# A change to a kernel

A Trainium2 kernel in Tile. Each change is traced through the code before it is run; then its result is given, and at the end why.

## The inputs

From the reference program:

~~~python
D_MODEL = 1024
BATCH = 1
SEQ = 256
DEPTH = 2
N_MIXERS = 2
N_META = 16
D_FF = 2816
CONV_WIDTH = 3
HEAD_DIM = 64
V_DIM = 2 * HEAD_DIM
N_HEADS = D_MODEL // (2 * HEAD_DIM)
ROT_DIM = HEAD_DIM // 4
ROPE_THETA = 500000.0
Q_BLOCK = 128
FRONT_PAD = Q_BLOCK - N_META
N_CONV_LAYERS = (DEPTH + N_MIXERS - 1) // N_MIXERS
N_ATTN_LAYERS = DEPTH // N_MIXERS
NORM_EPS = 1e-6
SUBLN_EPS = 1e-5
NEG_INF = -1e30
DEPTH_2 = 1
HEAD_DIM_2 = 128
DSA_HEADS = 4
MOBA_HEADS = 4
IDX_HEADS = 8
IDX_DIM = 64
DSA_TOPK_MAX = 256
MOBA_BLOCK = 256
MOBA_TOPK = 3
D_FF_2 = -(-8 * D_MODEL // 768) * 256
ROPE_THETA_2 = 10000.0
EPS = 1e-6
NEG = -1e30
DSA_Q_BLOCK = 128
MOBA_Q_BLOCK = 32
DSA_W = DSA_HEADS * HEAD_DIM_2
MOBA_W = MOBA_HEADS * HEAD_DIM_2
IN_SIZES = (DSA_W, DSA_W, DSA_W, IDX_HEADS * IDX_DIM, IDX_DIM, IDX_HEADS,
            MOBA_W, MOBA_W, MOBA_W, D_MODEL, D_MODEL)
IN_W = sum(IN_SIZES)
N_MOD = 6
_drawn_inputs = setup_inputs
def setup_inputs(seed=0):
    out = dict(first_inputs(seed))
    for name, value in second_inputs(seed + 1).items():
        if name != "x":
            out[name + "_2"] = value
    return out
def setup_inputs(seed=0):
    import zlib
    import numpy as np
    out = dict(_drawn_inputs(seed))
    spreads = {}
    factors = {'attn_subln_g': 4.648,
     'ln_ffn2': 3.121,
     'b_mod_2': 3.16,
     'g_mix_norm_2': 8.0,
     'g_ffn_norm_2': 6.875,
     'g_q_dsa_2': 8.0,
     'g_k_dsa_2': 8.0,
     'g_q_moba_2': 8.0,
     'g_k_moba_2': 8.0}
    for name, (base, spread) in spreads.items():
        noise = np.random.default_rng([zlib.crc32(name.encode()), seed]).standard_normal(out[name].shape)
        drawn = base * np.exp(spread * noise) if base else spread * noise
        out[name] = __import__('jax').numpy.asarray(drawn.astype(out[name].dtype))
    for name, factor in factors.items():
        out[name] = (out[name] * factor).astype(out[name].dtype)
    return out
~~~

## The kernel

This version passes the check below. Parts that the changes do not touch are left out, as marked.

~~~python
import math
from contextlib import ExitStack
import numpy as np
import concourse.bass as bass
import concourse.tile as tile
from concourse import mybir
from concourse._compat import with_exitstack
F32 = mybir.dt.float32
F32R = mybir.dt.float32r
BF = mybir.dt.bfloat16
AF = mybir.ActivationFunctionType
ALU = mybir.AluOpType
AX = mybir.AxisListType
D = 1024
DT = D // 128
SEQ = 256
META = 16
TOK = SEQ + META
DFF = 2816
FT = DFF // 128
HEADS = 8
EPS = 1e-6
SUB_EPS = 1e-5
LAMBDA_INIT = 0.8 - 0.6 * math.exp(-0.3 * 1)
NEG = -1e30
TAKEN = -3e38
TOPK = 64
IDX_SCALE = (8 ** -0.5) * (64 ** -0.5)
LOOK = 3
RAW = 4
COLS = {}
# ... lines 32 to 38 left out
NCOLS = _n
def a_order(kind):
    ncols, kts, first = A_STAGES[kind]
    tiles = []
    c = 0
    g = first
    while c < ncols:
        n = min(g, ncols - c)
        kt = kts[c % len(kts)]
        tiles += [(c + i, k) for k in range(kt) for i in range(n)]
        c += n
        g = 1
    return tiles
def a_depth(kind, c):
    kts = A_STAGES[kind][1]
    return kts[c % len(kts)]
A_STAGES = {
# ... lines 56 to 65 left out
SEQUENCE = [
# ... lines 67 to 70 left out
B_UNITS = 14
def stage_units(kind):
    if kind == "b2":
        return B_UNITS + 1
    return len(a_order(kind)) // 16
STD_UNITS = sum(stage_units(k) for k, _ in SEQUENCE) - 1
@with_exitstack
def block_kernel(ctx, tc, a, out):
    nc = tc.nc
    V, S, G, P = nc.vector, nc.scalar, nc.gpsimd, nc.tensor
    const = ctx.enter_context(tc.tile_pool(name="const", bufs=1))
    wp = ctx.enter_context(tc.tile_pool(name="wp", bufs=LOOK + 1))
    big = ctx.enter_context(tc.tile_pool(name="big", bufs=1))
    sc = ctx.enter_context(tc.tile_pool(name="sc", bufs=2))
    sm = ctx.enter_context(tc.tile_pool(name="sm", bufs=4))
    pp = ctx.enter_context(tc.tile_pool(name="pp", bufs=8, space=bass.MemoryType.PSUM))
    ctx.enter_context(tc.manual_schedule())
    def bank(name="bank"):
        return pp.tile([128, 512], F32, tag="ps", name=name)
    cols = const.tile([128, NCOLS], F32, name="cols")
    ident = const.tile([128, 128], F32, name="ident")
    identb = const.tile([128, 128], BF, name="identb")
    ones = const.tile([128, 1], F32, name="ones")
    half = const.tile([128, 4], F32, name="half")
    tri = const.tile([128, 128], F32, name="tri")
    trib = const.tile([128, 128], BF, name="trib")
    h = const.tile([128, DT, TOK], F32, name="h")
    modT = const.tile([128, 48], F32, name="modT")
    lamc = const.tile([128, 1], F32, name="lamc")
    post = const.tile([128, 2, 3, DT], F32, name="post")
    def col(name, j=0, n=1):
        o = COLS[name][0]
        return cols[:, o + j:o + j + n]
# ... lines 104 to 109 left out
    for kind, _ in SEQUENCE:
# ... lines 111 to 123 left out
    whi, wlo = {}, {}
    macc = {}
    csil = const.tile([128, DT], F32, name="csil")
    def push_dma(to=None):
        while st["dma"] < len(loads) and st["dma"] < st["use"] + RAW:
            i = st["dma"]
            kind, _, src = loads[i]
            r = wp.tile([128, 2048], F32, tag="raw", name="raw", bufs=RAW)
# ... lines 132 to 144 left out
    seq = [0]
    def later(d, fn):
        seq[0] += 1
        pending.append((st["slot"] + d, seq[0], fn))
    def mod_finish(j):
        acc = macc.pop(j)
        def go():
            p = bank("pmod")
            for i in range(2):
                P.transpose(p[:, i * 128:(i + 1) * 128], acc[:, 0, i * 128:(i + 1) * 128], ident)
            for i in range(2):
                S.activation(p[:, i * 128:(i + 1) * 128], p[:, i * 128:(i + 1) * 128], AF.Copy,
                             accum_out=modT[:, 2 * j + i:2 * j + i + 1])
            G.tensor_tensor(modT[:, 2 * j:2 * j + 2], modT[:, 2 * j:2 * j + 2], col("bmod", 2 * j, 2), op=ALU.add)
        G.tensor_tensor(acc[:, 0], acc[:, 0], acc[:, 1], op=ALU.add)
        later(24, go)
    def low():
        if st["lo"] is not None:
            f, st["lo"] = st["lo"], None
            f()
    def advance():
        del raws[st["use"]]
        st["use"] += 1
        st["part"] = 0
        push_dma()
    def split_part(limit):
# ... lines 171 to 173 left out
        kind, uu, _ = loads[st["use"]]
# ... lines 175 to 178 left out
        if kind == "m":
            if part == 0:
                macc[uu] = sc.tile([128, 2, 256], F32, tag="macc", name="macc")
# ... lines 182 to 195 left out
        if part == 0:
            whi[uu] = wp.tile([128, 2048], F32R, tag="whi", name="whi")
            wlo[uu] = wp.tile([128, 2048], F32R, tag="wlo", name="wlo")
# ... lines 199 to 203 left out
        def go():
            V.tensor_tensor(lo[:, s], r[:, s], hi[:, s], op=ALU.subtract)
            if last:
                advance()
# ... lines 208 to 211 left out
    def pump(limit):
        while split_part(limit):
            pass
    def slot(quiet=False):
        st["slot"] += 1
        g = st["slot"]
        due = sorted(p for p in pending if p[0] <= g)
        for p in due:
            pending.remove(p)
            p[2]()
        if quiet or g % 4:
            return
        uu, off = divmod(g, 16)
        nxt = loads[st["use"]] if st["use"] < len(loads) else None
        if off in (4, 12):
            if not (nxt and nxt[0] == "m"):
                split_part(uu + LOOK)
        elif nxt and (nxt[0] == "m" or nxt[1] < uu + LOOK):
            split_part(uu + LOOK)
    def flush():
        while pending:
            pending.sort()
            pending.pop(0)[2]()
    def ready(uu):
        while st["use"] < len(loads) and (loads[st["use"]][0] == "m" or loads[st["use"]][1] <= uu):
            if loads[st["use"]][0] == "m" and uu in whi:
                break
            split_part(uu)
    def mm3(p, wh, wl, xh, xl, first, last):
        P.matmul(p, lhsT=wh, rhs=xh, start=first, stop=False)
        P.matmul(p, lhsT=wh, rhs=xl, start=False, stop=False)
        P.matmul(p, lhsT=wl, rhs=xh, start=False, stop=last)
    def stage_a(si, xh, xl, n_of, done, tail=None):
        kind, _ = SEQUENCE[si]
# ... lines 246 to 248 left out
        for i, (c, k) in enumerate(order):
            kt = a_depth(kind, c)
            uu, j = base + i // 16, i % 16
            if j == 0:
                ready(uu)
            if k == 0:
                ps[c] = bank("col")
            h_, l_, n = n_of(c, k, xh, xl)
            s = slice(j * 128, (j + 1) * 128)
            mm3(ps[c][:, :n], whi[uu][:, s], wlo[uu][:, s], h_, l_, k == 0, k == kt - 1)
            if j == 15:
                del whi[uu], wlo[uu]
            if k == kt - 1:
                done(c, ps.pop(c))
            if tail is not None and i == len(order) - 4:
                tail()
            slot(quiet=tail is not None and i >= len(order) - 3)
    OFFS = {TOK: ((0, 0, 16), (16, 16, 128), (144, 144, 128)), SEQ: ((0, 0, 128), (128, 128, 128))}
    def col_sums(p, t, T, first, last):
        for j, (o, _, _) in enumerate(OFFS[T]):
            P.matmul(p[:, j:j + 1], lhsT=t[:, o:o + 128], rhs=ones, start=first and j == 0,
                     stop=last and j == len(OFFS[T]) - 1, skip_group_check=True)
    def stat_fin(p, T, scale, eps):
        n = len(OFFS[T])
        v = sm.tile([128, 4], F32, tag="stv", name="stv")
        V.tensor_scalar(v[:, :n], p[:, :n], scale, eps, op0=ALU.mult, op1=ALU.add)
        r = sm.tile([128, 4], F32, tag="str", name="str")
        G.tensor_tensor(r[:, :n], v[:, :n], half[:, :n], op=ALU.pow)
        return r
    def stat_cols(parts, T, scale, eps):
        p = bank("pst")
        for i, t in enumerate(parts):
            col_sums(p, t, T, i == 0, i == len(parts) - 1)
        return stat_fin(p, T, scale, eps)
    def stat_bcast(r, T):
        p = bank("pbc")
        for j, (_, d, _) in enumerate(OFFS[T]):
            P.transpose(p[:, d:d + 128], r[:, j:j + 1].to_broadcast([128, 128]), ident)
        return p
    def split_xk(xh, xl, hv, k, gname):
        S.activation(xh[:, k], hv[:, k], AF.Copy, scale=col(gname, k))
        V.scalar_tensor_tensor(xl[:, k], hv[:, k], col(gname, k), xh[:, k], op0=ALU.mult, op1=ALU.subtract)
    def square_into(acc, hv, k, T, eng):
        if k == 0:
            S.activation(acc[:, :T], hv[:, 0], AF.Square)
        else:
            q = sc.tile([128, TOK], F32, tag="sq", name="sq", bufs=3)
            S.activation(q[:, :T], hv[:, k], AF.Square)
            eng.tensor_tensor(acc[:, :T], acc[:, :T], q[:, :T], op=ALU.add)
    def new_acc():
        return sc.tile([128, TOK], F32, tag="acc", name="acc")
    def postnorm_evac(T, pcol):
        fg = big.tile([128, DT, T], F32, tag="fg", name="fg")
        acc = new_acc()
        X = {}
        def done(c, p):
            if c == 0:
                S.activation(acc[:, :T], p[:, :T], AF.Square)
            else:
                q = sc.tile([128, TOK], F32, tag="sq", name="sq", bufs=3)
                S.activation(q[:, :T], p[:, :T], AF.Square)
                if c == DT - 1:
                    X["q"] = q
                    V.tensor_scalar(fg[:, c], p[:, :T], pcol(c), None, op0=ALU.mult)
                    return
                later(2, lambda: V.tensor_tensor(acc[:, :T], acc[:, :T], q[:, :T], op=ALU.add))
            S.activation(fg[:, c], p[:, :T], AF.Copy, scale=pcol(c))
        def tail():
            X["p"] = bank("pst")
            col_sums(X["p"], acc, T, True, False)
        def finish(hv, gname, need_r2=False):
            flush()
            col_sums(X["p"], X["q"], T, False, True)
            r = stat_fin(X["p"], T, 1.0 / D, EPS)
            pb = stat_bcast(r, T)
            rs = sc.tile([128, TOK], F32, tag="rs", name="rs", bufs=1)
            V.tensor_tensor(fg[:, 0], fg[:, 0], pb[:, :T], op=ALU.mult)
            S.activation(rs[:, :T], pb[:, :T], AF.Copy)
            xh = big.tile([128, DT, T], F32R, tag="xh", name="xh") if gname else None
            xl = big.tile([128, DT, T], F32R, tag="xl", name="xl") if gname else None
            nd = 3
            for k in range(nd, DT):
                G.tensor_tensor(fg[:, k], fg[:, k], rs[:, :T], op=ALU.mult)
            a2 = new_acc() if gname else None
            sq = []
            def hi(k):
                if gname:
                    S.activation(xh[:, k], hv[:, k], AF.Copy, scale=col(gname, k))
            def lo(k):
                if gname:
                    V.scalar_tensor_tensor(xl[:, k], hv[:, k], col(gname, k), xh[:, k], op0=ALU.mult,
                                           op1=ALU.subtract)
            def square(k):
                if gname:
                    square_into(a2, hv, k, T, G)
                else:
                    q = sc.tile([128, TOK], F32, tag="sq", name="sq", bufs=3)
                    S.activation(q[:, :T], hv[:, k], AF.Square)
                    col_sums(X["p2"], q, T, k == 0, k == DT - 1)
            if not gname:
                X["p2"] = bank("pst")
            for k in range(DT):
                if 0 < k < nd:
                    V.tensor_tensor(fg[:, k], fg[:, k], rs[:, :T], op=ALU.mult)
                V.tensor_tensor(hv[:, k], hv[:, k], fg[:, k], op=ALU.add)
                hi(k)
                if k >= 1:
                    lo(k - 1)
                    if k >= 2:
                        square(k - 2)
            lo(DT - 1)
            square(DT - 2)
            square(DT - 1)
            if not gname:
                return X["p2"]
            return xh, xl, deferred(a2, T, need_r2)
        return done, tail, finish
    def deferred(acc, T, need_r2=False):
        R = {}
        def go():
            R["col"] = stat_cols([acc], T, 1.0 / D, EPS)
        def go2():
            p = stat_bcast(R["col"], T)
            b = sc.tile([128, TOK], F32, tag="rb", name="rb", bufs=1)
            S.activation(b[:, :T], p[:, :T], AF.Copy)
            R["b"] = b
            if need_r2:
                b2 = sc.tile([128, TOK], F32, tag="rb2", name="rb2", bufs=1)
                V.tensor_tensor(b2[:, :T], b[:, :T], b[:, :T], op=ALU.mult)
                R["b2"] = b2
        later(24, go)
        later(29, go2)
        return R
    def plain(T):
        return lambda c, k, xh, xl: (xh[:, k], xl[:, k], T)
    def split_out(dh, dl, z, scale=None):
        if scale is None:
            S.activation(dh, z, AF.Copy)
            V.tensor_tensor(dl, z, dh, op=ALU.subtract)
        else:
            S.activation(dh, z, AF.Copy, scale=scale)
            V.scalar_tensor_tensor(dl, z, scale, dh, op0=ALU.mult, op1=ALU.subtract)
    def ffn(si, xh, xl, T, R, done2, tail2=None):
        with tc.tile_pool(name="ffn", bufs=1) as fp:
            ah = fp.tile([128, FT, TOK], F32R, name="ah")
            al = fp.tile([128, FT, TOK], F32R, name="al")
            ffn_body(si, xh, xl, T, R, done2, tail2, ah, al)
    def ffn_body(si, xh, xl, T, R, done2, tail2, ah, al):
        keep = {}
        def done(c, p):
# ... lines 399 to 403 left out
            s = sc.tile([128, TOK], F32, tag="sg", name="sg")
            u_ = sc.tile([128, TOK], F32, tag="us", name="us")
            if R is not None:
                g_ = sc.tile([128, TOK], F32, tag="gs", name="gs")
                V.tensor_tensor(g_[:, :T], pg[:, :T], R["b"][:, :T], op=ALU.mult)
                S.activation(s[:, :T], g_[:, :T], AF.Silu)
                V.tensor_tensor(u_[:, :T], pu[:, :T], R["b"][:, :T], op=ALU.mult)
            else:
                S.activation(s[:, :T], pg[:, :T], AF.Silu)
            def e1():
                V.tensor_tensor(u_[:, :T], s[:, :T], u_[:, :T] if R is not None else pu[:, :T], op=ALU.mult)
                S.activation(ah[:, m, :T], u_[:, :T], AF.Copy)
            def e2():
                V.tensor_tensor(al[:, m, :T], u_[:, :T], ah[:, m, :T], op=ALU.subtract)
            later(2, e1)
            later(5, e2)
        stage_a(si, xh, xl, plain(T), done)
        stage_a(si + 1, ah, al, lambda c, k, xh_, xl_: (xh_[:, k, :T], xl_[:, k, :T], T), done2, tail2)
    push_dma()
    G.memset(half, -0.5)
    G.memset(ones, 1.0)
    S.activation(csil, col("c", 0, DT), AF.Silu)
    nc.gpsimd.dma_start(ident, a["ident"])
    nc.gpsimd.dma_start(tri, a["tri"])
    xh = big.tile([128, DT, TOK], F32R, tag="xh", name="xh")
    xl = big.tile([128, DT, TOK], F32R, tag="xl", name="xl")
    for k in range(DT):
        split_xk(xh, xl, h, k, "f100")
        if k < 4:
            split_part(0)
    a0 = new_acc()
    for k in range(DT):
        square_into(a0, h, k, TOK, G)
        if k % 2:
            split_part(1)
    R = deferred(a0, TOK)
    G.tensor_copy(identb, ident)
    G.tensor_copy(trib, tri)
    for l in range(2):
        for i, p_ in enumerate(("f1", "mx", "f2")):
            G.tensor_scalar(post[:, l, i], col(f"{p_}{l}1", 0, DT), 1.0 if p_ == "mx" else 0.5, None, op0=ALU.mult)
    def pcol(l, i):
        return lambda c: post[:, l, i, c:c + 1]
    done, tail, finish = postnorm_evac(TOK, pcol(0, 0))
    ffn(0, xh, xl, TOK, R, done, tail)
    xh, xl, R = finish(h, "mx00", need_r2=True)
    mp = ctx.enter_context(ExitStack())
    mx = mp.enter_context(tc.tile_pool(name="conv", bufs=1))
    z2 = mx.tile([128, 2, DT, TOK], F32R, name="z2")
    zh, zl = z2[:, 0], z2[:, 1]
    keep = {}
    def conv_done(c, p):
# ... lines 456 to 460 left out
        t = sc.tile([128, TOK], F32, tag="gs", name="cv")
        uu_ = sc.tile([128, TOK], F32, tag="us", name="uu")
        y = sc.tile([128, TOK], F32, tag="sg", name="yy")
        b = sc.tile([128, TOK], F32, tag="pn", name="bb", bufs=3)
        V.tensor_tensor(t, pc_[:, :TOK], R["b2"], op=ALU.mult)
        V.tensor_tensor(uu_, px_[:, :TOK], t, op=ALU.mult)
        S.activation(y, uu_, AF.Copy, scale=col("cw2", m))
        V.tensor_tensor(b, pb_[:, :TOK], R["b"], op=ALU.mult)
        later(2, lambda: conv2(m, y, uu_, b))
    def conv2(m, y, uu_, b):
        V.scalar_tensor_tensor(y[:, 1:], uu_[:, :TOK - 1], col("cw1", m), y[:, 1:], op0=ALU.mult, op1=ALU.add)
        V.scalar_tensor_tensor(y[:, 2:], uu_[:, :TOK - 2], col("cw0", m), y[:, 2:], op0=ALU.mult, op1=ALU.add)
        V.tensor_tensor(y, b, y, op=ALU.mult)
        S.activation(zh[:, m], y, AF.Copy)
        later(2, lambda: V.tensor_tensor(zl[:, m], y, zh[:, m], op=ALU.subtract))
# ... lines 476 to 479 left out
    xh, xl, R = finish(h, "f200")
    done, tail, finish = postnorm_evac(TOK, pcol(0, 2))
    ffn(4, xh, xl, TOK, R, done, tail)
    xh, xl, R = finish(h, "f110")
    done, tail, finish = postnorm_evac(TOK, pcol(1, 0))
    ffn(6, xh, xl, TOK, R, done, tail)
    xh, xl, R = finish(h, "mx10")
    mp = ctx.enter_context(ExitStack())
    mx = mp.enter_context(tc.tile_pool(name="attn", bufs=1))
    at2 = mp.enter_context(tc.tile_pool(name="attn2", bufs=2))
    tabs = mx.tile([128, 6, TOK], F32, name="tabs")
    rot, rr = tabs[:, 0:2], tabs[:, 2:6]
    nc.gpsimd.dma_start(rot, a["rot"])
    lrow = mx.tile([128, 256], F32, name="lrow")
    nc.gpsimd.dma_start(lrow, bass.AP(tensor=a["lam"].tensor, offset=a["lam"].offset, ap=[[0, 128], [1, 256]]))
    subg = const.tile([128, 1], F32, name="subg")
    z3 = mx.tile([128, 2, DT, SEQ], F32R, name="z3")
    zh, zl = z3[:, 0], z3[:, 1]
    def attn_consts():
        t = at2.tile([128, 64], F32, tag="l64", name="l64")
        l2 = sm.tile([128, 4], F32, tag="l2", name="l2")
# ... lines 501 to 508 left out
        for i in range(2):
            V.tensor_tensor(rr[:, i], rot[:, i], R["b"], op=ALU.mult)
            V.tensor_scalar(rr[:, 2 + i], rr[:, i], 0.125, None, op0=ALU.mult)
    later(30, attn_consts)
    SHUF = [(i + 8) if i < 8 else (i - 8) if i < 16 else i for i in range(32)]
    def head(hd, pq, pk, pv):
        X = {}
        def rope(p, lo, hi, ti, name):
            n = hi - lo
            s = sc.tile([128, TOK], F32, tag="sg", name="rs")
            V.stream_shuffle(s[:, :n], p[:, :n], SHUF)
            t = at2.tile([128, TOK], F32, tag=name, name=name)
            V.tensor_tensor(t[:, :n], p[:, :n], rr[:, ti, lo:hi], op=ALU.mult)
            V.tensor_tensor(s[:, :n], s[:, :n], rr[:, ti + 1, lo:hi], op=ALU.mult)
            V.tensor_tensor(t[:, :n], t[:, :n], s[:, :n], op=ALU.add)
            return t
        def s_q():
            X["q"] = rope(pq, META, TOK, 2, "aq")
        def s_k():
            X["k"] = rope(pk, 0, TOK, 0, "ak")
        def s_v():
            vr = sc.tile([128, TOK], F32, tag="gs", name="vr")
            S.activation(vr, pv[:, :TOK], AF.Copy)
            X["vr"] = vr
        def s_vt():
            p = bank("pvt")
            for j, (o, _, _) in enumerate(OFFS[TOK]):
                P.transpose(p[:, j * 128:(j + 1) * 128], X["vr"][:, o:o + 128], ident)
            vt = at2.tile([128, 3, 128], F32, tag="vt", name="vt")
            S.activation(vt[:16, 0], p[:16, 0:128], AF.Copy, scale=R["col"][:16, 0:1])
            for j in (1, 2):
                S.activation(vt[:, j], p[:, j * 128:(j + 1) * 128], AF.Copy, scale=R["col"][:, j:j + 1])
            X["vt"] = vt
        def score(p, o, c, qt):
            nk = META + 128 * (qt + 1)
            P.matmul(p[:, o:o + nk], lhsT=X["q"][64 * c:64 * c + 64, qt * 128:(qt + 1) * 128],
                     rhs=X["k"][64 * c:64 * c + 64, 0:nk], start=True, stop=False)
            P.matmul(p[:, o + nk - 128:o + nk], lhsT=identb, rhs=trib, start=False, stop=True)
        def s_sc(c):
            p = bank("psc")
            score(p, 0, c, 0)
            score(p, 144, c, 1)
            if c == 0:
                X["mx"] = sm.tile([128, 4], F32, tag="mx", name="mx")
                X["sum"] = sm.tile([128, 4], F32, tag="sum", name="sum")
                X["e"] = at2.tile([128, 2, 144 + 272], F32, tag="ee", name="ee")
            for qt, s in ((0, slice(0, 144)), (1, slice(144, 416))):
                j = 2 * qt + c
                V.tensor_reduce(X["mx"][:, j:j + 1], p[:, s], axis=AX.X, op=ALU.max, negate=True)
                S.activation(X["e"][:, c, s], p[:, s], AF.Exp, bias=X["mx"][:, j:j + 1],
                             accum_out=X["sum"][:, j:j + 1])
        def s_a():
            r = sm.tile([128, 4], F32, tag="rcp", name="rcp")
            V.reciprocal(r, X["sum"])
            rl = sm.tile([128, 2], F32, tag="rcl", name="rcl")
            V.tensor_scalar(rl, r[:, 1:4:2], lamc, None, op0=ALU.mult)
            e = X["e"]
            for qt, s in ((0, slice(0, 144)), (1, slice(144, 416))):
                V.tensor_scalar(e[:, 1, s], e[:, 1, s], rl[:, qt:qt + 1], None, op0=ALU.mult)
                V.scalar_tensor_tensor(e[:, 0, s], e[:, 0, s], r[:, 2 * qt:2 * qt + 1], e[:, 1, s],
                                       op0=ALU.mult, op1=ALU.add)
        def s_at():
            e = X["e"]
            pm, pk_ = bank("patm"), bank("patk")
            P.transpose(pm[:, 0:128], e[:, 0, 0:128], ident)
            P.transpose(pm[:, 128:256], e[:, 0, 144:272], ident)
            P.transpose(pk_[:, 0:128], e[:, 0, 16:144], ident)
            P.transpose(pk_[:, 128:256], e[:, 0, 160:288], ident)
            P.transpose(pk_[:, 256:384], e[:, 0, 288:416], ident)
            am = at2.tile([16, 256], F32, tag="am", name="am")
            at = at2.tile([128, 384], F32, tag="at", name="at")
            S.activation(am, pm[:16, 0:256], AF.Copy)
            S.activation(at, pk_[:, 0:384], AF.Copy)
            X["am"], X["at"] = am, at
        def s_pv():
            am, at, vt = X["am"], X["at"], X["vt"]
            p = bank("ppv")
            P.matmul(p[:, 0:128], lhsT=am[:, 0:128], rhs=vt[:16, 0], start=True, stop=False)
            P.matmul(p[:, 0:128], lhsT=at[:, 0:128], rhs=vt[:, 1], start=False, stop=True)
            P.matmul(p[:, 128:256], lhsT=am[:, 128:256], rhs=vt[:16, 0], start=True, stop=False)
            P.matmul(p[:, 128:256], lhsT=at[:, 128:256], rhs=vt[:, 1], start=False, stop=False)
            P.matmul(p[:, 128:256], lhsT=at[:, 256:384], rhs=vt[:, 2], start=False, stop=True)
            q = sc.tile([128, TOK], F32, tag="sq", name="sq", bufs=3)
            ss = sm.tile([128, 2], F32, tag="ss", name="ss")
            for j in range(2):
                S.activation(q[:, 0:128], p[:, j * 128:(j + 1) * 128], AF.Square, accum_out=ss[:, j:j + 1])
            v_ = sm.tile([128, 2], F32, tag="ssv", name="ssv")
            V.tensor_scalar(v_, ss, 1.0 / 128, SUB_EPS, op0=ALU.mult, op1=ALU.add)
            r = sm.tile([128, 2], F32, tag="ssr", name="ssr")
            G.tensor_tensor(r, v_, half[:, 0:2], op=ALU.pow)
            o = at2.tile([128, 256], F32, tag="os", name="os")
            for j in range(2):
                S.activation(o[:, j * 128:(j + 1) * 128], p[:, j * 128:(j + 1) * 128], AF.Copy,
                             scale=r[:, j:j + 1])
            X["o"] = o
        def s_ot():
            p = bank("pot")
            for j in range(2):
                P.transpose(p[:, j * 128:(j + 1) * 128], X["o"][:, j * 128:(j + 1) * 128], ident)
            split_out(zh[:, hd], zl[:, hd], p[:, :256], scale=subg)
        for d, f in ((1, s_v), (1, s_q), (1, s_k), (6, s_vt), (10, lambda: s_sc(0)), (12, lambda: s_sc(1)),
                     (20, s_a), (26, s_at), (33, s_pv), (41, s_ot)):
            later(d, f)
    keep2 = {}
    def qkv_done(c, p):
        keep2[c] = p
        hd = c // 3
        if c % 3 == 2:
            head(hd, *(keep2.pop(3 * hd + i) for i in range(3)))
    def qkv_n(c, k, xh_, xl_):
        if c % 3 == 0:
            return xh_[:, k, META:], xl_[:, k, META:], SEQ
        return xh_[:, k], xl_[:, k], TOK
    stage_a(8, xh, xl, qkv_n, qkv_done)
# ... lines 623 to 626 left out
    xh, xl, R = finish(hx, "f210")
# ... lines 628 to 630 left out
    def mod(i, k=0, n=1):
        return modT[:, 8 * i + k:8 * i + k + n]
    gsc = const.tile([128, 2, DT], F32, name="gsc")
    for i, (m, g) in enumerate(((1, "gm"), (4, "gf"))):
        V.scalar_tensor_tensor(gsc[:, i], mod(m, 0, DT), 1.0, col(g, 0, DT), op0=ALU.add, op1=ALU.mult)
    def modnorm(i, pst):
        r = stat_fin(pst, SEQ, 1.0 / D, EPS)
        pb = stat_bcast(r, SEQ)
        rs = sc.tile([128, TOK], F32, tag="rs", name="rs", bufs=1)
        xh = big.tile([128, DT, SEQ], F32R, tag="xh", name="xh")
        xl = big.tile([128, DT, SEQ], F32R, tag="xl", name="xl")
        t = big.tile([128, DT, SEQ], F32, tag="fg", name="xn")
        V.tensor_tensor(t[:, 0], hx[:, 0], pb[:, :SEQ], op=ALU.mult)
        S.activation(rs[:, :SEQ], pb[:, :SEQ], AF.Copy)
        for k in range(3, DT):
            G.tensor_tensor(t[:, k], hx[:, k], rs[:, :SEQ], op=ALU.mult)
        def lo(k):
            V.tensor_tensor(xl[:, k], t[:, k], xh[:, k], op=ALU.subtract)
        for k in range(DT):
            if 0 < k < 3:
                V.tensor_tensor(t[:, k], hx[:, k], rs[:, :SEQ], op=ALU.mult)
            V.tensor_scalar(t[:, k], t[:, k], gsc[:, i, k:k + 1], mod(3 * i, k), op0=ALU.mult, op1=ALU.add)
            S.activation(xh[:, k], t[:, k], AF.Copy)
            if k:
                lo(k - 1)
        lo(DT - 1)
        return xh, xl
    xh, xl = modnorm(0, pst2)
    mp = ctx.enter_context(ExitStack())
    mx = mp.enter_context(tc.tile_pool(name="b2", bufs=1))
    sp = ctx.enter_context(ExitStack())
    at2 = sp.enter_context(tc.tile_pool(name="b2s", bufs=2))
    pre = mx.tile([128, 8, 128], F32, tag="bra", name="pre")
    rot2 = pre[:, 0:4].rearrange("p (f c) d -> p f c d", f=2)
    grow = pre[:, 4:8]
    roti = mx.tile([128, 2, 2, 64], F32, name="roti")
    kiT = mx.tile([128, SEQ], F32, name="kiT")
    wi = mx.tile([128, 2, 8], F32, name="wi")
    nc.gpsimd.dma_start(rot2, a["rot2"])
    nc.gpsimd.dma_start(roti, a["roti"])
    nc.gpsimd.dma_start(grow, a["grow"])
    rg = big.tile([128, 4, 2, 2, 128], F32, tag="fg", name="rg")
    def b_consts():
        for i in range(4):
            if i in (0, 2):
                V.tensor_scalar(grow[:, i], grow[:, i], 128 ** -0.5, None, op0=ALU.mult)
            for c in range(2):
                V.tensor_tensor(rg[:, i, 0, c], rot2[:, 0, c], grow[:, i], op=ALU.mult)
                for hf in range(2):
                    V.tensor_tensor(rg[:, i, 1, c, 64 * hf:64 * hf + 64], rot2[:, 1, c, 64 * hf:64 * hf + 64],
                                    grow[:, i, 64 * (1 - hf):64 * (2 - hf)], op=ALU.mult)
    later(20, b_consts)
    qiT = mx.tile([128, 4, SEQ], F32, name="qiT")
    msk = mx.tile([128, 2, 256], BF, name="msk")
    o2 = mx.tile([128, 2, 8, SEQ], F32R, name="o2")
    oh, ol = o2[:, 0], o2[:, 1]
    def idx_rope(dst, src, nh, c):
        n = nh * 64
        ck = roti[:, 0, c][:, None, :].to_broadcast([128, nh, 64])
        t = sc.tile([128, 256], F32, tag="gs", name="it")
        V.tensor_tensor(t[:, :n].rearrange("p (h d) -> p h d", d=64), src.rearrange("p (h d) -> p h d", d=64), ck,
                        op=ALU.mult)
        s4 = src.rearrange("p (h f d) -> p h f d", f=2, d=32)
        t2 = sc.tile([128, 256], F32, tag="us", name="it2")
        d4 = t2[:, :n].rearrange("p (h f d) -> p h f d", f=2, d=32)
        for f in range(2):
            sk = roti[:, 1, c, 32 * f:32 * f + 32][:, None, :].to_broadcast([128, nh, 32])
            V.tensor_tensor(d4[:, :, f], s4[:, :, 1 - f], sk, op=ALU.mult)
        V.tensor_tensor(dst, t[:, :n], t2[:, :n], op=ALU.add)
    def qi_done(uq, c, p):
        t = at2.tile([128, 256], F32, tag="os", name="qr")
        idx_rope(t, p[:, 0:256], 4, c)
        def tr():
            q = bank("pqi")
            for j in range(2):
                P.transpose(q[:, j * 128:(j + 1) * 128], t[:, j * 128:(j + 1) * 128], ident)
            S.activation(qiT[:, 2 * uq:2 * uq + 2, c * 128:(c + 1) * 128],
                         q[:, 0:256].rearrange("p (j t) -> p j t", j=2), AF.Copy)
        later(6, tr)
    def ki_done(c, p):
        t = sc.tile([128, 2, 64], F32, tag="pn", name="kr", bufs=3)
        idx_rope(t[:, 0], p[:, 0:64], 1, c)
        V.tensor_scalar(wi[:, c], p[:, 64:72], IDX_SCALE, None, op0=ALU.mult)
        G.tensor_copy(t[:, 1], t[:, 0])
        def tr():
            q = bank("pki")
            P.transpose(q[:, 0:128], t.rearrange("p a d -> p (a d)"), ident)
            S.activation(kiT[:, c * 128:(c + 1) * 128], q[:, 0:128], AF.Copy)
        later(6, tr)
        later(12 + 6 * c, lambda: idx_scores(c))
    accs = {}
    def idx_scores(c):
        n = 128 * (c + 1)
        acc = sc.tile([128, TOK], F32, tag=("rb", "rb2")[c], name="iacc", bufs=1)
        accs[c] = acc
        def pair(j):
            for b in range(2):
                p = bank("pix")
                P.matmul(p[:, 0:n], lhsT=qiT[64 * b:64 * b + 64, j, c * 128:(c + 1) * 128],
                         rhs=kiT[64 * b:64 * b + 64, 0:n], start=True, stop=True)
                r = sc.tile([128, TOK], F32, tag="sq", name="ir", bufs=3)
                S.activation(r[:, :n], p[:, :n], AF.Relu)
                w = wi[:, c, 2 * j + b:2 * j + b + 1]
                if j == 0 and b == 0:
                    V.tensor_scalar(acc[:, :n], r[:, :n], w, None, op0=ALU.mult)
                else:
                    V.scalar_tensor_tensor(acc[:, :n], r[:, :n], w, acc[:, :n], op0=ALU.mult, op1=ALU.add)
        for j in range(4):
            later(1 + 3 * j + c, lambda j=j: pair(j))
        later(14 + 3 * c, lambda: topk(c))
    def topk(c):
        n = 128 * (c + 1)
        acc = accs.pop(c)
        V.tensor_tensor(acc[:, n - 128:n], acc[:, n - 128:n], tri, op=ALU.add)
        w = [sc.tile([128, TOK], F32, tag="sg", name="tk") for _ in range(2)]
        m8 = sm.tile([128, 8], F32, tag="m8", name="m8")
        state = {"cur": acc}
        def rnd(i):
            cur = state["cur"]
            V.max(m8, cur[:, :n])
            nxt = w[i % 2]
            V.match_replace(nxt[:, :n], m8, cur[:, :n], TAKEN)
            state["cur"] = nxt
        def last():
            cur = state["cur"]
            t = sc.tile([128, TOK], F32, tag="sq", name="tm", bufs=3)
            V.tensor_scalar(t[:, :n], cur[:, :n], -2.5e38, NEG, op0=ALU.is_gt, op1=ALU.mult)
            if c == 1:
                V.tensor_copy(msk[:, c, 0:128], t[:, 0:128])
            V.tensor_tensor(msk[:, c, n - 128:n], t[:, n - 128:n], tri, op=ALU.add)
        for i in range(TOPK // 8):
            later(1 + 2 * i, lambda i=i: rnd(i))
        later(1 + TOPK // 4, last)
    def qk_done(gi, dst, c, p):
        q = sc.tile([128, TOK], F32, tag="sq", name="sq", bufs=3)
        ss = sm.tile([128, 2], F32, tag="ss", name="ss")
        for j in range(2):
            S.activation(q[:, 0:128], p[:, j * 128:(j + 1) * 128], AF.Square, accum_out=ss[:, j:j + 1])
        v_ = sm.tile([128, 2], F32, tag="ssv", name="ssv")
        V.tensor_scalar(v_, ss, 1.0 / 128, EPS, op0=ALU.mult, op1=ALU.add)
        r = sm.tile([128, 2], F32, tag="ssr", name="ssr")
        G.tensor_tensor(r, v_, half[:, 0:2], op=ALU.pow)
        def ro():
            t = sc.tile([128, 256], F32, tag="gs", name="qn")
            for j in range(2):
                S.activation(t[:, j * 128:(j + 1) * 128], p[:, j * 128:(j + 1) * 128], AF.Copy, scale=r[:, j:j + 1])
            o = at2.tile([128, 256], F32, tag="os", name="qo")
            t2 = sc.tile([128, 256], F32, tag="us", name="qt2")
            ck = rg[:, gi, 0, c][:, None, :].to_broadcast([128, 2, 128])
            V.tensor_tensor(o.rearrange("p (h d) -> p h d", d=128), t.rearrange("p (h d) -> p h d", d=128), ck,
                            op=ALU.mult)
            s4 = t.rearrange("p (h f d) -> p h f d", f=2, d=64)
            d4 = t2.rearrange("p (h f d) -> p h f d", f=2, d=64)
            for f in range(2):
                sk = rg[:, gi, 1, c, 64 * f:64 * f + 64][:, None, :].to_broadcast([128, 2, 64])
                V.tensor_tensor(d4[:, :, f], s4[:, :, 1 - f], sk, op=ALU.mult)
            V.tensor_tensor(o, o, t2, op=ALU.add)
            def tr():
                pt = bank("pqt")
                for j in range(2):
                    P.transpose(pt[:, j * 128:(j + 1) * 128], o[:, j * 128:(j + 1) * 128], ident)
                S.activation(dst[:, :, c * 128:(c + 1) * 128], pt[:, 0:256].rearrange("p (j t) -> p j t", j=2),
                             AF.Copy)
            later(5, tr)
        later(4, ro)
    def b_head(hd, q, k, v, dsa):
        X = {}
        def s_sc():
            p = bank("pbs")
            for c in range(2):
                o, n = 128 * c, 128 * (c + 1)
                if dsa:
                    P.matmul(p[:, o:o + n], lhsT=identb, rhs=msk[:, c, 0:n], start=True, stop=False)
                    P.matmul(p[:, o:o + n], lhsT=q[:, c * 128:(c + 1) * 128], rhs=k[:, 0:n], start=False, stop=True)
                else:
                    P.matmul(p[:, o:o + n], lhsT=q[:, c * 128:(c + 1) * 128], rhs=k[:, 0:n], start=True, stop=False)
                    P.matmul(p[:, o + n - 128:o + n], lhsT=identb, rhs=trib, start=False, stop=True)
            mx = sm.tile([128, 2], F32, tag="mx", name="mx2")
            su = sm.tile([128, 2], F32, tag="sum", name="su2")
            e = at2.tile([128, 384], F32, tag="at", name="e2")
            for c, s in ((0, slice(0, 128)), (1, slice(128, 384))):
                V.tensor_reduce(mx[:, c:c + 1], p[:, s], axis=AX.X, op=ALU.max, negate=True)
                S.activation(e[:, s], p[:, s], AF.Exp, bias=mx[:, c:c + 1], accum_out=su[:, c:c + 1])
            X["e"], X["su"] = e, su
        def s_n():
            e = X["e"]
            r = sm.tile([128, 2], F32, tag="rcp", name="rc2")
            V.reciprocal(r, X["su"])
            for c, s in ((0, slice(0, 128)), (1, slice(128, 384))):
                V.tensor_scalar(e[:, s], e[:, s], r[:, c:c + 1], None, op0=ALU.mult)
        def s_t():
            p = bank("pbt")
            for j in range(3):
                P.transpose(p[:, j * 128:(j + 1) * 128], X["e"][:, j * 128:(j + 1) * 128], ident)
            t = at2.tile([128, 384], F32, tag="ee", name="et2")
            S.activation(t, p[:, 0:384], AF.Copy)
            X["t"] = t
        def s_pv():
            p = bank("pbo")
            P.matmul(p[:, 0:256], lhsT=v[:, 0], rhs=X["t"][:, 0:256], start=True, stop=False)
            P.matmul(p[:, 128:256], lhsT=v[:, 1], rhs=X["t"][:, 256:384], start=False, stop=True)
            split_out(oh[:, hd], ol[:, hd], p[:, 0:256])
        return s_sc, s_n, s_t, s_pv
    def run_head(d, steps):
        for off, f in zip((0, 5, 8, 12), steps):
            later(d + off, f)
    base = stage_base[12]
    BU = ["qi", "qi", "ki"] + [n + str(i) for b in "ab" for i in range(2) for n in ("k", "q", "v")]
    assert len(BU) == B_UNITS + 1
    XT = {}
    def b_done(bu, c, p):
        n = BU[bu]
        if n == "qi":
            qi_done(bu, c, p)
        elif n == "ki":
            ki_done(c, p)
        else:
            br = 0 if bu < 9 else 1
            if n[0] in "kq":
                key = (n[0], bu)
                if c == 0:
                    XT[key] = at2.tile([128, 2, SEQ], F32, tag=n[0] + "T", name=n[0] + "T")
                qk_done(2 * br + (n[0] == "k"), XT[key], c, p)
            else:
                if c == 0:
                    XT["v", bu] = at2.tile([128, 2, 2, 128], F32, tag="vT", name="vT")
                v = XT["v", bu]
                S.activation(v[:, :, c], p[:, 0:256].rearrange("p (h d) -> p h d", h=2), AF.Copy)
                if c == 1:
                    k_, q_ = XT["k", bu - 2], XT["q", bu - 1]
                    hp = (bu - 3) // 3
                    for i in range(2):
                        wait = 10 if br else 14
                        steps = b_head(2 * hp + i, q_[:, i], k_[:, i], v[:, i], br == 0)
                        run_head(wait + 6 * i, steps)
    for bu in range(B_UNITS + 1):
        uu = base + bu
        if bu == 1:
            continue
        if bu == 0:
            ps = {(b, c): bank("bcol") for b in range(2) for c in range(2)}
            for k in range(DT):
                if k % 4 == 0:
                    ready(uu + k // 4)
                wu = uu + k // 4
                for b in range(2):
                    s = slice(((k % 4) * 2 + b) * 256, ((k % 4) * 2 + b + 1) * 256)
                    for c in range(2):
                        t = slice(c * 128, (c + 1) * 128)
                        p = ps[b, c][:, 0:256]
                        P.matmul(p, lhsT=xh[:, k, t], rhs=whi[wu][:, s], start=k == 0, stop=False)
                        P.matmul(p, lhsT=xh[:, k, t], rhs=wlo[wu][:, s], start=False, stop=False)
                        P.matmul(p, lhsT=xl[:, k, t], rhs=whi[wu][:, s], start=False, stop=k == DT - 1)
                        if k == DT - 1:
                            b_done(b, c, ps[b, c])
                        slot()
            continue
        ready(uu)
        w = 72 if bu == 2 else 256
        for c in range(2):
            t = slice(c * 128, (c + 1) * 128)
            p = bank("bcol")
            for k in range(DT):
                s = slice(k * w, (k + 1) * w)
                P.matmul(p[:, :w], lhsT=xh[:, k, t], rhs=whi[uu][:, s], start=k == 0, stop=False)
                P.matmul(p[:, :w], lhsT=xh[:, k, t], rhs=wlo[uu][:, s], start=False, stop=False)
                P.matmul(p[:, :w], lhsT=xl[:, k, t], rhs=whi[uu][:, s], start=False, stop=k == DT - 1)
                if k == DT - 1:
                    b_done(bu, c, p)
                slot()
    bra = mx.tile([128, DT, SEQ], F32, tag="bra", name="bra")
    def bra_done(c, p):
        S.activation(bra[:, c], p[:, :SEQ], AF.Copy)
    stage_a(13, oh, ol, plain(SEQ), bra_done)
    flush()
    sp.close()
    mg = mp.enter_context(tc.tile_pool(name="merge", bufs=1))
    mh = mg.tile([128, DT, SEQ], F32R, name="mh")
    ml = mg.tile([128, DT, SEQ], F32R, name="ml")
    keep3 = {}
    def merge_done(c, p):
        j, i = divmod(c, 3)
        if i < 2:
            t = sc.tile([128, TOK], F32, tag=("gs", "us")[i], name="bt")
# ... lines 915 to 923 left out
    def merge_n(c, k, xh_, xl_):
        if c % 3 == 2:
            return oh[:, 4 + k], ol[:, 4 + k], SEQ
        return xh_[:, k], xl_[:, k], SEQ
    stage_a(14, xh, xl, merge_n, merge_done)
    acc2 = new_acc()
    Y = {}
    def out2_done(c, p):
        V.scalar_tensor_tensor(hx[:, c], p[:, :SEQ], mod(2, c), hx[:, c], op0=ALU.mult, op1=ALU.add)
        if c < DT - 1:
            later(1, lambda: square_into(acc2, hx, c, SEQ, G))
        else:
            Y["q"] = sc.tile([128, TOK], F32, tag="sq", name="sq", bufs=3)
            S.activation(Y["q"][:, :SEQ], hx[:, c], AF.Square)
    def out2_tail():
        Y["p"] = bank("pst")
        col_sums(Y["p"], acc2, SEQ, True, False)
    stage_a(15, mh, ml, plain(SEQ), out2_done, out2_tail)
    mp.close()
    flush()
    col_sums(Y["p"], Y["q"], SEQ, False, True)
    xh, xl = modnorm(1, Y["p"])
    def fin(c, p):
        o = sc.tile([128, TOK], F32, tag="pn", name="fo", bufs=3)
        V.scalar_tensor_tensor(o[:, :SEQ], p[:, :SEQ], mod(5, c), hx[:, c], op0=ALU.mult, op1=ALU.add)
        nc.sync.dma_start(out[c], o[:, :SEQ])
    ffn(16, xh, xl, SEQ, None, fin)
    flush()
def _tiles(w):
    k, n = w.shape
    return w.reshape(k // 128, 128, n // 128, 128)
def _pack(kind, cols):
    t = np.stack([cols[c][k] for c, k in a_order(kind)])
    return np.ascontiguousarray(t.reshape(-1, 16, 128, 128).transpose(0, 2, 1, 3)).reshape(-1, 128, 2048)
def _col_list(w):
    t = _tiles(w)
    return [t[:, :, c, :] for c in range(t.shape[2])]
def _interleave(*ws):
    ls = [_col_list(w) for w in ws]
    return [l[i] for i in range(len(ls[0])) for l in ls]
def _b_unit(w):
    return np.ascontiguousarray(w.reshape(DT, 128, w.shape[1]).transpose(1, 0, 2)).reshape(128, -1)
def _rope(n, dim, theta):
    inv = np.float32(theta) ** (-np.arange(0, dim, 2, dtype=np.float32) / np.float32(dim))
    ang = np.arange(n, dtype=np.float32)[:, None] * inv.astype(np.float32)[None, :]
    return np.cos(ang).astype(np.float32), np.sin(ang).astype(np.float32)
def _arrays(i):
    A = {}
    h = np.concatenate([i["meta_tokens"], i["x"][0]], axis=0)
    A["hT"] = np.ascontiguousarray(h.T.reshape(DT, 128, TOK).transpose(1, 0, 2))
    def vec(v):
        return v.reshape(-1, 128).T
# ... lines 976 to 986 left out
    A["lam"] = np.ascontiguousarray(i["attn_lambda"][0].reshape(1, 256))
    A["ident"] = np.eye(128, dtype=np.float32)
    r = np.arange(128)
    A["tri"] = np.where(r[None, :] <= r[:, None], np.float32(0), np.float32(NEG)).astype(np.float32)
# ... lines 991 to 999 left out
    def table(dim):
        c_, s_ = _rope(SEQ, dim, 10000.0)
        t = np.stack([np.concatenate([c_, c_], 1), np.concatenate([-s_, s_], 1)])
        return np.ascontiguousarray(t.reshape(2, 2, 128, dim).transpose(2, 0, 1, 3))
    A["rot2"] = table(128)
    A["roti"] = table(64)
    g = np.stack([i[n][0] for n in ("g_q_dsa_2", "g_k_dsa_2", "g_q_moba_2", "g_k_moba_2")])
# ... lines 1007 to 1011 left out
    def gu(w):
        return _pack("gu", _interleave(w[:, :DFF], w[:, DFF:]))
    def ffn(w1, w2_):
        return [gu(w1), _pack("down", _col_list(w2_))]
# ... lines 1016 to 1018 left out
    bu = [qi]
# ... lines 1020 to 1023 left out
    W = []
# ... lines 1025 to 1042 left out
def kernel(**inputs):
# ... lines 1044 to 1047 left out
    aps = {n[3:]: nc.dram_tensor(n, v.shape, mybir.dt.from_np(v.dtype), kind="ExternalInput").ap()
           for n, v in arrays.items()}
    out = nc.dram_tensor("out_dram", (DT, 128, SEQ), F32, kind="ExternalOutput").ap()
# ... lines 1051 to 1056 left out
~~~

## The check

Each version is built for the chip and then run in the instruction-level simulator with its race detector on. The run must end, and the outputs must be finite and agree with the reference within bounds. A version can fail by a data race, a semaphore race, a deadlock, NaN or inf, wrong values, a read of memory that it has not written, or a refusal by the build. The simulator fills memory that was never written with NaN and refuses most reads of bytes that still belong to an earlier tile. Tile gives a tile its slot at its first write; tiles of one tag take their slots in the order in which the code first writes them, while other ready work may be reordered; a deadlock over slots is found when the kernel is built.

## Change 1, to the kernel above

~~~diff
--- before.py
+++ after.py
@@ -329,8 +329,7 @@
             nd = 3
             for k in range(nd, DT):
                 G.tensor_tensor(fg[:, k], fg[:, k], rs[:, :T], op=ALU.mult)
-            a2 = new_acc() if gname else None
-            sq = []
+            a2 = new_acc()
             def hi(k):
                 if gname:
                     S.activation(xh[:, k], hv[:, k], AF.Copy, scale=col(gname, k))
@@ -342,9 +341,14 @@
                 if gname:
                     square_into(a2, hv, k, T, G)
                 else:
+                    if k < 5:
+                        square_into(a2, hv, k, T, V)
+                        return
+                    if k == 5:
+                        col_sums(X["p2"], a2, T, True, False)
                     q = sc.tile([128, TOK], F32, tag="sq", name="sq", bufs=3)
                     S.activation(q[:, :T], hv[:, k], AF.Square)
-                    col_sums(X["p2"], q, T, k == 0, k == DT - 1)
+                    col_sums(X["p2"], q, T, False, k == DT - 1)
             if not gname:
                 X["p2"] = bank("pst")
             for k in range(DT):
@@ -606,8 +610,8 @@
             for j in range(2):
                 P.transpose(p[:, j * 128:(j + 1) * 128], X["o"][:, j * 128:(j + 1) * 128], ident)
             split_out(zh[:, hd], zl[:, hd], p[:, :256], scale=subg)
-        for d, f in ((1, s_v), (1, s_q), (1, s_k), (6, s_vt), (10, lambda: s_sc(0)), (12, lambda: s_sc(1)),
-                     (20, s_a), (26, s_at), (33, s_pv), (41, s_ot)):
+        when = (1, 1, 1, 6, 10, 12, 20, 30, 37, 46) if hd < HEADS - 1 else (1, 1, 1, 5, 9, 10, 16, 24, 30, 38)
+        for d, f in zip(when, (s_v, s_q, s_k, s_vt, lambda: s_sc(0), lambda: s_sc(1), s_a, s_at, s_pv, s_ot)):
             later(d, f)
     keep2 = {}
     def qkv_done(c, p):
@@ -670,16 +674,14 @@
     nc.gpsimd.dma_start(roti, a["roti"])
     nc.gpsimd.dma_start(grow, a["grow"])
     rg = big.tile([128, 4, 2, 2, 128], F32, tag="fg", name="rg")
-    def b_consts():
-        for i in range(4):
-            if i in (0, 2):
-                V.tensor_scalar(grow[:, i], grow[:, i], 128 ** -0.5, None, op0=ALU.mult)
-            for c in range(2):
-                V.tensor_tensor(rg[:, i, 0, c], rot2[:, 0, c], grow[:, i], op=ALU.mult)
-                for hf in range(2):
-                    V.tensor_tensor(rg[:, i, 1, c, 64 * hf:64 * hf + 64], rot2[:, 1, c, 64 * hf:64 * hf + 64],
-                                    grow[:, i, 64 * (1 - hf):64 * (2 - hf)], op=ALU.mult)
-    later(20, b_consts)
+    for i in range(4):
+        if i in (0, 2):
+            G.tensor_scalar(grow[:, i], grow[:, i], 128 ** -0.5, None, op0=ALU.mult)
+        G.tensor_tensor(rg[:, i, 0], rot2[:, 0], grow[:, i][:, None, :].to_broadcast([128, 2, 128]), op=ALU.mult)
+        for hf in range(2):
+            o = slice(64 * hf, 64 * hf + 64)
+            G.tensor_tensor(rg[:, i, 1, :, o], rot2[:, 1, :, o],
+                            grow[:, i, 64 * (1 - hf):64 * (2 - hf)][:, None, :].to_broadcast([128, 2, 64]), op=ALU.mult)
     qiT = mx.tile([128, 4, SEQ], F32, name="qiT")
     msk = mx.tile([128, 2, 256], BF, name="msk")
     o2 = mx.tile([128, 2, 8, SEQ], F32R, name="o2")
@@ -707,7 +709,17 @@
             S.activation(qiT[:, 2 * uq:2 * uq + 2, c * 128:(c + 1) * 128],
                          q[:, 0:256].rearrange("p (j t) -> p j t", j=2), AF.Copy)
         later(6, tr)
-    def ki_done(c, p):
+    def ki_done(p):
+        r = sc.tile([128, TOK], F32, tag="gs", name="kw")
+        S.activation(r[:72, :SEQ], p[:72, :SEQ], AF.Copy)
+        def tr():
+            q = bank("pkw")
+            for c in range(2):
+                P.transpose(q[:, c * 128:c * 128 + 72], r[:72, c * 128:(c + 1) * 128], ident[:72, :72])
+            for c in range(2):
+                ki_rope(c, q[:, c * 128:c * 128 + 72])
+        later(3, tr)
+    def ki_rope(c, p):
         t = sc.tile([128, 2, 64], F32, tag="pn", name="kr", bufs=3)
         idx_rope(t[:, 0], p[:, 0:64], 1, c)
         V.tensor_scalar(wi[:, c], p[:, 64:72], IDX_SCALE, None, op0=ALU.mult)
@@ -842,8 +854,6 @@
         n = BU[bu]
         if n == "qi":
             qi_done(bu, c, p)
-        elif n == "ki":
-            ki_done(c, p)
         else:
             br = 0 if bu < 9 else 1
             if n[0] in "kq":
@@ -886,7 +896,17 @@
                         slot()
             continue
         ready(uu)
-        w = 72 if bu == 2 else 256
+        if bu == 2:
+            p = bank("pki")
+            for k in range(DT):
+                mm3(p[:72, :SEQ], whi[uu][:, 72 * k:72 * k + 72], wlo[uu][:, 72 * k:72 * k + 72], xh[:, k], xl[:, k],
+                    k == 0, k == DT - 1)
+                if k == DT - 1:
+                    ki_done(p)
+                slot()
+                slot()
+            continue
+        w = 256
         for c in range(2):
             t = slice(c * 128, (c + 1) * 128)
             p = bank("bcol")
~~~

### Trace

1. The hunks in order.
- `finish`: `a2 = new_acc()` is now unconditional (tag `acc`, 2 bufs). Without `gname`, squares 0 to 4 go into `a2`, then `col_sums` puts `a2` into bank `p2`, then squares 5, 6, 7.
- `head`: new offsets, (1,1,1,6,10,12,20,30,37,46) for heads 0 to 6 and (1,1,1,5,9,10,16,24,30,38) for head 7. Touches at2 tags `vt`, `ee`, `am`, `at`, `os`.
- `b_consts`: inlined on GpSimd, writes `grow` and `rg` (tag `fg`).
- `ki_done(p)`: one [72, 256] bank, an SBUF copy `kw` (tag `gs`), transposes into `pkw`, then `ki_rope` for both c.
- `b_done`: `ki` branch removed.
- Loop: `bu == 2` has its own mm3 loop with two `slot()` calls per k.

2. `finish` without `gname`. The calls are square(0)..square(5) in trips k=2..7, then square(6) and square(7).
square(0) writes `acc` on ScalarE, and 1 to 4 add on VectorE through `sq`. At k==5, `col_sums(X["p2"], a2, T, True, False)` starts the group at j == 0 only. The later calls pass first=False and the last one passes last=True. Every element gets four terms, for squares 0-4, 5, 6 and 7. The bits of columns 1 and up are cleared by the j=0 start, so their first write overwrites; the Trainium skill's PSUM page gives that rule. The sum is the same eight squares. The older `acc` tile is last read by `tail`, earlier in the code. Closed.

3. `head`. Are producers still before consumers? Both offset tuples increase in the old step order, so q, k, vt, scores, `s_a`, `s_at`, `s_pv`, `s_ot` keep their order.
In steady state heads come 24 slots apart. `vt` spans 6 to 37, and head+2 writes its own at 54. `ee` spans 10 to 30, next but one at 58. `os` spans 37 to 46, next but one at 85. Two slots suffice.
For the stage that reads `zh`, head 7 ends at 38 instead of 41 and head 6 at 46-24 = 22 relative to head 7. The old 41 sufficed for k=7. Index k=6 comes one group width earlier, which is well after 22 for any width that satisfied 41.

4. The first group of stage 8 has a width in `A_STAGES`, which is left out. With width 6, heads 0, 1, 2 finish at i = 44, 47, 71. Head 2 writes `vt` at 77 while head 0 reads its own at 81. Can that lock? Head 0's `s_at` copies are at 74, so its `s_pv` matmuls need nothing that ScalarE issues after 77. TensorE reaches them and ScalarE proceeds. A width of 4 or 5 has no overlap. A wider one cannot be settled from the printed lines, so this place stays a minor risk.

5. Constants on GpSimd. `rot2[:, 0]` is [128,2,128] and `grow[:, i][:, None, :].to_broadcast([128, 2, 128])` matches. The half slices are [128,2,64] on all three operands. All lie in SBUF, which GpSimd can reach. Scaling hits i = 0 and 2 as before. `rg` takes the `fg` slot after modnorm's last `lo(DT - 1)`, which is earlier in the code. The DMAs write `pre` before. Closed by those lines.

6. `ki` product. `whi[uu][:, 72 * k:72 * k + 72]` is [128, 72] and `xh[:, k]` is [128, 256], so the output is 72 × 256 = w.T @ x, with rows 64 to 71 as the index weights. The unit layout k*72 is the one the old `s` used. The group starts at k == 0 and stops on the third matmul of k == 7. `P.transpose` takes [72,128] with `ident[:72, :72]` into [128,72] at columns 0 and 128 of one bank. `ki_rope` then reads `p[:, 0:64]` and `p[:, 64:72]` on VectorE with one PSUM input. `kw` is released by the transposes before the second `gs` tile of `idx_rope` needs a slot. Values are right.

7. Slot timing of the indexer. Let B be the slot value on entry to bu 2.
Old: `ki_done(0)` at B+7, `idx_scores(0)` at +12 = B+19, `topk(0)` at +14 = B+33. Rounds run at `1 + 2 * i`, so B+34, 36, ..., 48, and `last` comes at +17 = B+50. `ki_done(1)` was at B+15, `idx_scores(1)` at +18 = B+33, `topk(1)` at +17 = B+50, first round at B+51. The two top-k passes did not overlap, by one slot.
New: at k=7 the slot value is B+14, and `later(3, tr)` gives B+17 for both `ki_rope` calls.
c=0: `idx_scores` B+29, `topk` B+43, rounds B+44, 46, ..., 58, `last` B+60.
c=1: `idx_scores` B+35, pairs at B+37, 40, 43, 46, `topk` B+52, rounds B+53, 55, ..., 67, `last` B+69.
The passes now overlap from B+53 to B+60.

8. What do the passes share? `w = [sc.tile([128, TOK], F32, tag="sg", name="tk") for _ in range(2)]` with `sc` at `bufs=2`: each pass needs both `sg` slots. By B+53, c=0 has run rounds 0 to 4 (B+44 to B+52) and has written both its tiles. Round 5 at B+54 reads w[0] and writes w[1], round 6 reads w[1], and `last` reads `cur`. So neither tile can be released before VectorE instructions at B+54 and later.
At B+53, `V.match_replace(nxt[:, :n], m8, cur[:, :n], TAKEN)` of c=1 is the first write of a third `sg` tile. It needs a slot that only later VectorE instructions free.

9. Could the later rounds go ahead of the blocked one? The kernel enters `tc.manual_schedule()`, and VectorE is a strict FIFO by the Trainium skill's PSUM page, so in code order the wait never ends. A freely reordering scheduler could lift c=0's rounds over it. The passing code's offsets (33/50 against 50/51) fit a fixed order, in which the second pass must follow the first. The cycle is VectorE on itself: match_replace of c=1 waits for the release of `tk` of c=0, which waits for VectorE rounds behind it.

10. Remaining places. `m8` has 4 bufs. The accumulators use `rb` and `rb2`, one each. `msk` is complete at B+69, and the first DSA score is at B+63+14 = B+77. The PSUM banks in `tr` and `ki_rope` are all short-lived. None of these fails.

11. Weighing: the arithmetic of every hunk holds. The indexer's new timing makes two top-k passes compete for two `sg` slots within one in-order queue, which happens on every run if code order is kept. The forecast is a slot deadlock found at build. The residual doubt is whether the scheduler may reorder VectorE work around the blocked write.

Verdict before the run: it deadlocks (chance of passing: 12 in 100).

### Result

The version deadlocked.

~~~text
DeadlockException: Deadlock detected!
Tile raw_13068 (needed by I-13069, InstDMACopy from kernel.py::138) is waiting for a slot of tag 'raw' (without tag= or offset=, a tile's tag is its name) of pool 'wp' (bufs=4); all of that tag's slots are held by raw_12583, raw_12674, raw_12765, raw_12982.
Tile tk_13012 (needed by I-13023, InstMatchReplace from kernel.py::764) is waiting for a slot of tag 'sg' of pool 'sc' (bufs=2); all of that tag's slots are held by tk_12914, tk_12915.
If the tiles on a line above must be live at the same time, raise bufs= for their tag or give some of them another tag.
  line 1071, in kernel: with tile.TileContext(nc) as tc:
~~~

## Trying a fix

Steps 7 to 9 found this fault: `tk_13012`, needed by `InstMatchReplace` I-13023, is the second top-k pass's tile, and `tk_12914` and `tk_12915` are the first's. The `raw_13068` line likely follows from the stalled VectorE. Passes must again start 17 slots apart, before the masked scores.

~~~diff
--- before.py
+++ after.py
@@ -730,5 +730,5 @@
             S.activation(kiT[:, c * 128:(c + 1) * 128], q[:, 0:128], AF.Copy)
         later(6, tr)
-        later(12 + 6 * c, lambda: idx_scores(c))
+        later(8 + 14 * c, lambda: idx_scores(c))
     accs = {}
     def idx_scores(c):
~~~

From B+17, `idx_scores` falls at B+25 and B+39, `topk` at B+39 and B+56. The first pass's `last` is at B+56, the second's first round at B+57, so two `sg` slots suffice. `kiT` is written at B+23, before the pairs. `msk` is complete at B+73, before the score at B+77. No space is added. The remaining risk is a fault in the new index product or head timing that the deadlock hid. Chance of passing: 88 in 100.

The patched version passed the check.

The pass confirms that the shifted indexer builds and keeps its values and race checks; the patched version was not run on a chip. The patch cures the fault and gives up the overlap of the two top-k passes. "Passes must again start 17 slots apart" is too strong: by the printed rounds 14 slots suffice, and a separate tag for each pass would also do if SBUF has room for it. No run tested the change's other hunks alone.

## Why change 1 failed

By the check's text a tile takes its slot at its first write; the slot comes free only after the last use of the tile that held it. On one in-order queue, a write that waits for reads behind it never proceeds. Before the change `ki_done(1)` came eight slots after `ki_done(0)`, and that gap, with the nine slots that the `later` offsets add for c=1, kept the second `tk` pair behind the first pass's last read.

On a chip. The build stops while the instructions are being ordered, so no program exists and nothing reaches a chip.

The trace in hindsight. Steps 7 and 8 decided the case and hold. Step 9 left open whether the rounds of c=0 could be lifted over the blocked write; the deadlock shows that they were not. Step 4 left open the group width in `A_STAGES`, which is not printed; the patched version keeps the same head offsets and passes, so that doubt closes for this kernel.

To carry over. When a change shifts the slot at which deferred work is queued, recompute the first write and last read of each multi-slot scratch set for neighbouring calls. If at some first write the tiles of a tag that still have uses later in the code already fill its `bufs`, and one of the uses that must free a slot sits behind that write on the same in-order engine, the write can wait on it forever.
